# A change to a kernel

A Trainium2 kernel in raw Bass for eight cores. Each change is traced through the code before it is run; then its result is given, and at the end why.

## The inputs

From the reference program:

~~~python
D_MODEL = 2048
BATCH = 16
SEQ = 256
DEPTH = 1
DEC_BATCH = 4
DEC_SEQ = 2048
PAST_LEN = 256
GRID_W = 64
ATT_HEAD_DIM = 64
V_HEAD_DIM = 2 * ATT_HEAD_DIM
ATT_WIDTH = D_MODEL // 2
N_ATT_HEADS = ATT_WIDTH // V_HEAD_DIM
QK_WIDTH = N_ATT_HEADS * 2 * ATT_HEAD_DIM
SGU_WIDTH = D_MODEL // 2
SGU_GROUP_DIM = 128
N_SGU_GROUPS = SGU_WIDTH // SGU_GROUP_DIM
CHUNK = 128
MIX_WIDTH = ATT_WIDTH + SGU_WIDTH
IN_WIDTH = 2 * QK_WIDTH + ATT_WIDTH + 2 * SGU_WIDTH
D_FF = 4 * D_MODEL
Q_BLOCK = 128
ROPE_BASE = 10000.0
EPS = 1e-6
kernel_name = "hybrid_diffattn_sgu_dit_step"
def setup_inputs(seed: int = 0) -> dict:
    key = jax.random.key(seed)
    ks = jax.random.split(key, 24)
    f32 = jnp.float32
    nrm = lambda k, s, sc: jax.random.normal(k, s, f32) * sc
    L, D = DEPTH, D_MODEL
    return {
        "x_prompt": nrm(ks[0], (BATCH, SEQ, D), 1.0),
        "x_sample": nrm(ks[1], (DEC_BATCH, DEC_SEQ, D), 1.0),
        "cache_k": nrm(ks[2], (DEC_BATCH, L, PAST_LEN, N_ATT_HEADS, 2, ATT_HEAD_DIM), 1.0),
        "cache_v": nrm(ks[3], (DEC_BATCH, L, PAST_LEN, N_ATT_HEADS, V_HEAD_DIM), 1.0),
        "c": nrm(ks[4], (DEC_BATCH, D), 1.0),
        "c_ctx": nrm(ks[5], (D,), 1.0),
        "w_ada": nrm(ks[6], (L, D, 6 * D), 0.5 * D ** -0.5),
        "b_ada": nrm(ks[7], (L, 6 * D), 0.02),
        "norm1_w": 1.0 + nrm(ks[8], (L, D), 0.02),
        "norm2_w": 1.0 + nrm(ks[9], (L, D), 0.02),
        "w_in": nrm(ks[10], (L, D, IN_WIDTH), D ** -0.5),
        "q_norm_w": 1.0 + nrm(ks[11], (L, ATT_HEAD_DIM), 0.02),
        "k_norm_w": 1.0 + nrm(ks[12], (L, ATT_HEAD_DIM), 0.02),
        "lambda_q1": nrm(ks[13], (L, ATT_HEAD_DIM), 0.1),
        "lambda_k1": nrm(ks[14], (L, ATT_HEAD_DIM), 0.1),
        "lambda_q2": nrm(ks[15], (L, ATT_HEAD_DIM), 0.1),
        "lambda_k2": nrm(ks[16], (L, ATT_HEAD_DIM), 0.1),
        "subln_w": 1.0 + nrm(ks[17], (L, V_HEAD_DIM), 0.02),
        "sgu_norm_w": 1.0 + nrm(ks[18], (L, SGU_WIDTH), 0.02),
        "w_s": nrm(ks[19], (L, N_SGU_GROUPS, CHUNK, CHUNK), CHUNK ** -0.5),
        "b_s": 1.0 + nrm(ks[20], (L, N_SGU_GROUPS, CHUNK), 0.01),
        "w_o": nrm(ks[21], (L, MIX_WIDTH, D), MIX_WIDTH ** -0.5),
        "w_ff1": nrm(ks[22], (L, D, D_FF), D ** -0.5),
        "w_ff2": nrm(ks[23], (L, D_FF, D), D_FF ** -0.5),
    }
~~~

## The kernel

This version passes the check below. Parts that the changes do not touch are left out, as marked.

~~~python
import heapq
import math
from collections import deque
import numpy as np
import concourse.bass as bass
import concourse.mybir as mybir
from concourse.bass_utils import run_bass_kernel_spmd
F32 = mybir.dt.float32
BF16 = mybir.dt.bfloat16
AF = mybir.ActivationFunctionType
ALU = mybir.AluOpType
AX = mybir.AxisListType
D = 2048
# ... lines 14 to 17 left out
K = 1024
SB = 16512
# ... lines 20 to 30 left out
LAT = {"pe": 330.0, "act": 200.0, "dve": 150.0, "pool": 200.0}
class Node:
    __slots__ = ("eng", "dma", "sem", "val", "snap")
class Ev:
    __slots__ = ("done", "cbs")
    def __init__(self):
        self.done = False
        self.cbs = []
    def then(self, f):
        if self.done:
            f()
        else:
            self.cbs.append(f)
    def fire(self):
        self.done = True
        cbs, self.cbs = self.cbs, []
        for f in cbs:
            f()
class Pool:
    def __init__(self, S, items=()):
        self.S = S
# ... lines 52 to 54 left out
    def give(self, x):
        for r in self.want:
            if r[0] == "fix" and x in r[2]:
                r[2].discard(x)
                if not r[2]:
                    self.want.remove(r)
                    self.S.wake(r[3], None)
                return
        self.free.append(x)
        self.serve()
# ... lines 65 to 90 left out
class Sched:
    def __init__(self, nc):
        self.nc = nc
        self.eng = {"pe": nc.tensor, "act": nc.scalar, "dve": nc.vector, "pool": nc.gpsimd, "sp": nc.sync}
# ... lines 95 to 103 left out
        self.bank = [dict() for _ in range(8)]
# ... lines 105 to 110 left out
        self.seq = 0
# ... lines 112 to 121 left out
    def sbuf(self, name, shape, dt, off):
        h = self.nc.alloc_sbuf_tensor_at(name, list(shape), dt, offset=off)
        a = h[:]
        size = 2 if dt == BF16 else 4
        row = int(np.prod(shape[1:]))
        assert off % 32 == 0 and off + row * size <= SBEND, (name, off)
        self.tens[a.tensor.name] = ("s", off, row, size)
        return a
# ... lines 130 to 140 left out
        key = (ap.tensor.name, ap.offset, ap.ap)
# ... lines 142 to 162 left out
    def add(self, eng, fn, reads=(), writes=(), key=None, dr=(), dw=()):
        dma = key is not None
        deps = set()
        sr, sw, banks = [], [], set()
# ... lines 167 to 209 left out
        if dma and key in self.dlast:
# ... lines 211 to 231 left out
        wl = list(waits.items())
# ... lines 233 to 241 left out
        nd.eng = eng
# ... lines 243 to 279 left out
    def post(self, eng, cost, emit, lat, mode=None, nbytes=0, prio=None):
        ev = Ev()
        self.seq += 1
        heapq.heappush(self.q[eng], (self.prio if prio is None else prio, self.seq, ev, cost, emit, lat, mode, nbytes))
        self.backlog[eng] += cost
        self.at(0, lambda: self.dispatch(eng))
        return ev
# ... lines 287 to 289 left out
        _, _, ev, cost, emit, lat, mode, nbytes = heapq.heappop(self.q[eng])
# ... lines 291 to 335 left out
    def spawn(self, gen, prio):
        th = Thread()
        th.gen, th.prio, th.end = gen, prio, Ev()
        self.live += 1
        self.wake(th, None)
        return th.end
# ... lines 342 to 371 left out
            def one():
                n[0] -= 1
                if n[0] == 0:
                    self.wake(th, None)
# ... lines 376 to 384 left out
    def pick(self, costs):
        return min(costs, key=lambda e: max(self.until[e], self.now) + self.backlog[e] + costs[e])
    def is_ps(self, ap):
        return self.tens[ap.tensor.name][0] == "p"
    def mm(self, ops, mode="full", cost=None, prio=None):
        def fn(e):
            for o, l, r, st, sp in ops:
                ins = e.matmul(o, lhsT=l, rhs=r, start=st, stop=sp, skip_group_check=True)
            return ins
        if cost is None:
            cost = sum(count(o[2]) / 2.4 + 2.5 for o in ops) * 1.01
        return self.post("pe", cost, lambda: self.add("pe", fn, reads=[x for o in ops for x in (o[1], o[2])],
                                                      writes=[o[0] for o in ops]), LAT["pe"], mode=mode, prio=prio)
    def tr(self, ops, ident):
        def fn(e):
            for o, i in ops:
                ins = e.transpose(o, i, ident)
            return ins
        return self.post("pe", 57.0 * len(ops), lambda: self.add("pe", fn, reads=[o[1] for o in ops] + [ident],
                                                                 writes=[o[0] for o in ops]), LAT["pe"], mode="full")
    def cact(self, n, aps=0, accum=False):
        return (170 if n > 64 else 205) + 0.833 * n + 93 * aps + (190 if accum else 0)
    def cdve(self, aps, n, two=False, scal=0, accum=False):
# ... lines 408 to 416 left out
    def act(self, out, in_, func, bias=0.0, scale=1.0, accum=None):
        rd = [in_] + [x for x in (bias, scale) if not isinstance(x, float)]
        kw = {} if accum is None else {"accum_out": accum}
        return self.post("act", self.cact(count(in_), len(rd) - 1, accum is not None), lambda: self.add(
            "act", lambda e: e.activation(out=out, in_=in_, func=func, bias=bias, scale=scale, **kw),
            reads=rd, writes=[out] + ([accum] if accum is not None else [])), LAT["act"])
    def acts(self, ops, cost, table=()):
# ... lines 424 to 434 left out
    def tt(self, out, a, b, op, eng="dve"):
        if eng == "any":
            eng = self.pick({"dve": self.cdve((out, a, b), count(a), two=True), "pool": 150 + 2.5 * count(a)})
        cost = self.cdve((out, a, b), count(a), two=True) if eng == "dve" else 150 + 2.5 * count(a)
        return self.post(eng, cost, lambda: self.add(eng, lambda e: e.tensor_tensor(out=out, in0=a, in1=b, op=op),
                                                     reads=[a, b], writes=[out]), LAT[eng])
    def ts(self, out, a, s1, s2, op0, op1=ALU.bypass):
        rd = [a] + [x for x in (s1, s2) if x is not None and not isinstance(x, float)]
        kw = {} if s2 is None else {"op1": op1}
        return self.post("dve", self.cdve((out, a), count(a), scal=len(rd) - 1), lambda: self.add(
            "dve", lambda e: e.tensor_scalar(out=out, in0=a, scalar1=s1, scalar2=s2, op0=op0, **kw), reads=rd, writes=[out]), LAT["dve"])
    def affine(self, out, a, scale, bias):
        n = count(a)
        e = self.pick({"act": self.cact(n, 2 if bias is not None and scale is not None else 1), "dve": self.cdve((out, a), n, scal=2)})
        if scale is None:
            if e == "act":
                return self.act(out, a, AF.Identity, bias=bias)
            return self.ts(out, a, bias, None, ALU.add)
        if e == "act":
            if bias is None:
                return self.act(out, a, AF.Copy, scale=scale)
            return self.act(out, a, AF.Identity, bias=bias, scale=scale)
# ... lines 457 to 462 stand in the diff
        return self.post("dve", (140 + count(a)) / 0.96 + (85 if accum is not None else 0), lambda: self.add(
            "dve", lambda e: e.scalar_tensor_tensor(out=out, in0=a, scalar=s, in1=b, op0=op0, op1=op1, **kw),
            reads=rd, writes=[out] + ([accum] if accum is not None else [])), LAT["dve"])
    def copy(self, out, a, eng="any"):
        if eng == "any":
            eng = self.pick({"act": self.cact(count(a)), "dve": self.cdve((out, a), count(a))})
        if eng == "act":
            return self.act(out, a, AF.Copy)
        return self.post("dve", self.cdve((out, a), count(a)), lambda: self.add(
            "dve", lambda e: e.tensor_copy(out=out, in_=a), reads=[a], writes=[out]), LAT["dve"])
# ... lines 473 to 479 left out
    def load(self, out, src, key, cast=False, dr=(), prio=None, parts=1):
        if parts > 1:
# ... lines 482 to 484 left out
            def one():
                left[0] -= 1
                if not left[0]:
                    ev.fire()
# ... lines 489 to 491 left out
        eng = "pool" if cast else "sp"
# ... lines 493 to 495 left out
    def store(self, dst, in_, key, dw=(), prio=None, rows=128):
        nb = rows * count(in_) * (2 if in_.dtype == BF16 else 4)
        return self.post("sp", 450.0, lambda: self.add(
            "sp", lambda e: e.dma_start(out=dst, in_=in_), reads=[in_], key=key, dw=dw), 0, nbytes=nb, prio=prio)
    def turn(self, out, in_, key, sbuf_src=True, dr=(), prio=None):
        n = count(out)
        return self.post("sp", 300.0 + 1.7 * n, lambda: self.add(
            "sp", lambda e: e.dma_start_transpose(out=out, in_=in_), reads=[in_] if sbuf_src else [], writes=[out], key=key, dr=dr),
            0, nbytes=n * 256 * 2, prio=prio)
# ... lines 505 to 509 left out
def count(ap):
    return int(np.prod([n for _, n in ap.ap[1:]]))
def bview(ap, dims):
    return bass.AP(ap.tensor, ap.offset, [list(ap.ap[0])] + [list(d) for d in dims])
def flat(ap):
    n = len(ap.shape)
    if n == 2:
        return ap
    names = "abcd"[:n - 1]
    return ap.rearrange("p %s -> p (%s)" % (" ".join(names), " ".join(names)))
def build_program():
    nc = bass.Bass("TRN2", target_bir_lowering=False)
    def din(name, shape):
        return nc.dram_tensor(name, list(shape), F32, kind="ExternalInput").ap()
    def dout(name, shape):
        return nc.dram_tensor(name, list(shape), F32, kind="ExternalOutput").ap()
# ... lines 526 to 528 left out
    wa0 = din("wa0", [8, 128, 8192]); wa1 = din("wa1", [32, 128, 4096])
    bcol = din("bcol", [128, 4, 16, 2]); brow = din("brow", [16, 16, 32])
    nwc = din("nwc", [128, 2, 16, 2])
    wqkv = din("wqkv", [12, 128, 4096])
    wg = din("wg", [4, 128, 4096]); wu = din("wu", [8, 128, 2048]); wo = din("wo", [4, 128, 8192])
    wf1 = din("wf1", [32, 128, 4096]); wf2 = din("wf2", [32, 128, 4096])
    qkw = din("qkw", [128, 4, 64]); lamv = din("lamv", [128, 4, 64])
    sublnw = din("sublnw", [128, 128]); sgunw = din("sgunw", [128, 8])
# ... lines 537 to 544 left out
    def xrows(tt):
        return xp[tt * 128:(tt + 1) * 128, :] if tt < 4 else xs[(tt - 4) * 128:(tt - 3) * 128, :]
    def yrows(tt):
        return yp[tt * 128:(tt + 1) * 128, :] if tt < 4 else ys[(tt - 4) * 128:(tt - 3) * 128, :]
    S = Sched(nc)
    PS = S.psum("ps")
    PSB = PS.bitcast(BF16)
    banks = Pool(S, range(8))
    def bank(j):
        return PS[:, j * 512:(j + 1) * 512]
    def bank16(j):
        return PSB[:, j * 1024:(j + 1) * 1024]
# ... lines 557 to 562 left out
    identb = const("identb", [128, 128], BF16)
    scT = const("scT", [128, 16, 32], BF16)
    A1 = const("A1", [128, 16, 2]); S1 = const("S1", [128, 16, 2])
    A2 = const("A2", [128, 16, 2]); S2 = const("S2", [128, 16, 2])
    nw_t = const("nw_t", [128, 2, 16, 2]); bcol_t = const("bcol_t", [128, 4, 16, 2])
    sel_t = const("sel_t", [128, 2]); subw = const("subw", [128, 128]); sgw = const("sgw", [128, 8])
    qkw_t = const("qkw_t", [128, 4, 64])
    neglam = const("neglam", [128, 1]); epsc = const("epsc", [128, 1])
    gp = const("gp", [16, 4, 32])
    gsts = Pool(S, [const("gst%d" % i, [16, 32]) for i in range(2)])
    brs = [const("br%d" % i, [16, 32]) for i in range(2)]
    stats = Pool(S, [const("st%d" % i, [128, 8]) for i in range(24)])
    modc = const("modc", [128, 4, 2])
    assert o[0] <= 6 * K, o[0]
    cosq = S.sbuf("cosq", [128, 8, 64], BF16, SB + 6 * K); sinq = S.sbuf("sinq", [128, 8, 64], BF16, SB + 7 * K)
# ... lines 578 to 588 stand in the diff
    KT, QT, VV = [], [], []
    for i in range(2):
        b = b0 + i * SLOT
        KT.append(S.sbuf("KT%d" % i, [128, 22, 2, 128], BF16, b))
        QT.append(S.sbuf("QT%d" % i, [128, 12, 2, 128], BF16, b + 11264))
        VV.append(S.sbuf("VV%d" % i, [128, 22, 2, 130], BF16, b + 11264 + 6144))
    slot1 = b0 + SLOT
    z1 = b0 + 2 * SLOT
    p1 = z1 + 16 * K
    sqs = Pool(S, [S.sbuf("sq%d" % i, [128, 512], F32, z1 + i * 2048) for i in range(2)])
# ... lines 599 to 604 stand in the diff
    Ps = Pool(S)
    modl = S.sbuf("modl", [128, 256], F32, p1 + 12 * K)
# ... lines 607 to 623 stand in the diff
    def link(op, ev):
        op.then(ev.fire)
# ... lines 626 to 660 stand in the diff
        a = S.memset(scT, 0.0)
        yield S.act(cE_t, cT_t, AF.Exp, scale=-1.0)
        yield S.act(cE_t, cE_t, AF.Ln, bias=1.0)
# ... lines 664 to 686 stand in the diff
        yield ops + [ld]
        yield [S.tt(dst.rearrange("p t (h d) -> p t h d", h=2), bview(tab[:, 0, 0:1], ((32, n), (0, 2), (1, 32))),
                    bview(qkw_t[:, w, 0:1], ((0, n), (32, 2), (1, 32))), ALU.mult) for dst, n, w in ((cosk, 16, 2), (cosq, 8, 0))]
        yield S.load(tab, rsin, "tab", cast=False)
        for dst, n, w in ((sink, 16, 3), (sinq, 8, 1)):
            for hf in range(2):
                done.append(S.stt(dst[:, :, hf * 32:hf * 32 + 32], tab[:, 0:n, :], 2.0 * hf - 1.0,
                                  qkw_t[:, w:w + 1, hf * 32:hf * 32 + 32].to_broadcast([128, n, 32]), ALU.mult, ALU.mult))
        done.append(S.ts(subw, subw, 1.0 - LAM_INIT, None, ALU.mult))
        yield [S.tt(lam_p[:, j, :], lam_t[:, 2 * j, :], lam_t[:, 2 * j + 1, :], ALU.mult) for j in range(2)]
        st = yield stats
        yield S.red(st[:, 0:2], lam_p)
        yield S.act(st[:, 2:4], st[:, 0:2], AF.Exp)
        yield S.tt(neglam, st[:, 3:4], st[:, 2:3], ALU.subtract)
        yield S.ts(neglam, neglam, -LAM_INIT, None, ALU.add)
# ... lines 702 to 709 stand in the diff
        yield S.mm([(b[:, i * 2:i * 2 + 2], mod[:, i * 128:(i + 1) * 128], sel_t, i == 0, i == m - 1) for i in range(m)],
                   mode="f32", cost=110.0 * m)
        src = b[:, 0:2 * m].rearrange("p (k r) -> p k r", r=2)
        bc = bcol_t[:, 2 * which + ch, k0:k0 + m, :]
        A, B = (A1, S1) if which == 0 else (A2, S2)
        if ch == 0:
            yield S.tt(B[:, k0:k0 + m, :], src, bc, ALU.add)
        else:
            yield S.tt(modc[:, 0:m, :], src, bc, ALU.add)
            yield S.stt(A[:, k0:k0 + m, :], modc[:, 0:m, :], 1.0, nw_t[:, which, k0:k0 + m, :], ALU.add, ALU.mult)
    def ada0():
        yield [sc_ev, const_ev]
        for u in range(8):
# ... lines 723 to 731 stand in the diff
            if u % 2 == 1:
                mod_ev[u // 2].fire()
# ... lines 734 to 745 stand in the diff
    def early_tile(tt):
        yield [xnev[tt], ident_ev]
        src = xn[xnbuf[tt]]
        last = []
        for q in range(2):
            j = yield banks
            yield S.tr([(bank16(j)[:, i * 128:(i + 1) * 128], src[:, (q * 8 + i) * 128:(q * 8 + i + 1) * 128]) for i in range(8)], identb)
            c = S.copy(hT[:, q * 8:q * 8 + 8, tt * 128:(tt + 1) * 128], bank16(j).rearrange("p (k t) -> p k t", k=8))
            c.then(lambda j=j: banks.give(j))
            last.append(c)
# ... lines 756 to 790 stand in the diff
    QTev = [evs(6) for _ in range(4)]
    VVev = [evs(11) for _ in range(4)]
    proj_end, att_end, sc_end, av_done = evs(4), evs(5), evs(5), evs(5)
    outs = [t2s] + [t3s] * 3
    chains = {p: [] for p in range(4)}
    for e in (att_end, sc_end, av_done):
        e[4].fire()
    def chain_qk(b, kind, t0, p, op):
# ... lines 799 to 815 stand in the diff
        yield S.red(st, g8(sq))
# ... lines 817 to 831 stand in the diff
                    ops.append(S.tt(bview(kf[:, hf * 16:hf * 16 + 1], ((64, 8), (32, 2), (1, 16))),
# ... lines 833 to 856 stand in the diff
        ct, sn = (cosq, sinq) if kind == "q" else (cosk, sink)
        ops = [S.tt(bview(t1, ((256, 2), (64, 4), (1, 64))), bview(zn, ((256, 2), (64, 4), (1, 64))),
                    bview(ct[:, ti, :], ((64, 2), (0, 4), (1, 64))), ALU.mult, eng="any" if PO else "dve")]
        d3 = ((256, 2), (64, 4), (1, 32))
        for hf in range(2):
# ... lines 862 to 872 stand in the diff
        s = p % 2
        yield [op, att_end[p - 2 if p >= 2 else 4]]
        dst = VV[s][:, t0:t0 + 2, :, 0:128]
        v4 = lambda a: a.rearrange("p (t h d) -> p t h d", t=2, h=2)
        sv_rows = sv[t0 * 128:(t0 + 2) * 128, p * 256:(p + 1) * 256].rearrange("(t p) n -> p t n", p=128) if t0 < 4 else None
        if t0 < 4:
            vf = yield outs[p]
            yield S.copy(vf, bank(b))
            banks.give(b)
            yield S.copy(dst, v4(vf))
        else:
            yield S.copy(dst, v4(bank(b)))
            banks.give(b)
        VVev[p][t0 // 2].fire()
        if t0 < 4:
            S.store(sv_rows, vf.rearrange("p (t n) -> p t n", t=2), "sk").then(lambda: S.at(STORE_SLACK if p else 0.0, lambda: outs[p].give(vf)))
# ... lines 889 to 894 stand in the diff
                              "cv%d" % t, cast=True))
        kj = yield krs
        ops.append(S.load(kr[kj].rearrange("p (t n) -> p t n", t=2), ck[:, p * 256:(p + 1) * 256].rearrange("(t p) n -> p t n", p=128),
                          "ck", cast=True))
        yield ops
        VVev[p][10].fire()
        yield S.turn(KT[s][:, 20:22].rearrange("p t h n -> p (t h) n"), kr[kj], "kr%d" % kj)
        krs.give(kj)
        KTev[p][10].fire()
    def spawn_chain(b, kind, t0, p, op):
        g = chain_v(b, t0, p, op) if kind == "v" else chain_qk(b, kind, t0, p, op)
        chains[p].append(S.spawn(g, CH if p == 0 else 22))
    def proj_bank(W, kind, t0, p):
        b = yield banks
        for i in range(2):
            for k0 in range(0, 16, 4):
                op = S.mm([(bank(b)[:, i * 256:(i + 1) * 256], hts(kc, t0 + i), W[:, kc, :], kc == 0, kc == 15) for kc in range(k0, k0 + 4)])
# ... lines 912 to 967 stand in the diff
    ada_end, ada_mm_end = Ev(), Ev()
    def ada1():
        def row_sums(c, u, stores):
            yield stores
            yield gtok
            b = brs[u % 2]
            yield [S.load(b, brow[:, c * 8 + u, :], "br%d" % (u % 2)), S.load(gp, bass.AP(gpart.tensor, (c * 8 + u) * 2048, [[32, 16], [512, 4], [1, 32]]), "gp", dr=[("gp", c, u, r) for r in range(2)])]
            yield ROW_SLACK
            gst = yield gsts
            yield S.red(gst, bview(gp, ((1, 32), (32, 4))))
# ... lines 978 to 984 left out
        def tiles(i0, i1, w, name, m):
            nxt = S.load(flat(w), wa1[i0], name, cast=True, parts=4)
            for i in range(i0, i1):
# ... lines 988 to 991 left out
                j = yield banks
                yield ada_mm(w, bank(j), 256)
                if i < i1 - 1:
                    nxt = S.load(flat(w), wa1[i + 1], name, cast=True, parts=4)
                yield S.copy(m, bank(j)[:, 0:256])
                if chunk < 2:
                    yield from ada_cols(m, bank(j), 256, chunk, u * 2, 1)
                    banks.give(j)
                else:
                    banks.give(j)
# ... lines 1002 to 1008 stand in the diff
        ada_end.fire()
        yield wo_end
        yield h2raw
        yield from tiles(24, 32, g2w, "g2w", modf)
        yield ends
        link(gate_load(1, g2_t), g2_ev)
    att_ev = [evs(8) for _ in range(6)]
    Stok, Otok = Pool(S, [0]), Pool(S, [0])
    O = [bank(4), bank(5)]
    def finalize(h, q0, op):
        yield op
        st = yield stats
# ... lines 1021 to 1034 left out
        t0 = q0 // 128
# ... lines 1036 to 1039 left out
    def attention(p):
# ... lines 1041 to 1047 left out
        items = []
# ... lines 1049 to 1101 left out
            def one():
                left[0] -= 1
                if left[0] == 0:
                    Stok.give(0)
# ... lines 1106 to 1159 left out
        for n, (nb, t0) in enumerate(GORD):
# ... lines 1161 to 1182 left out
        ops = [S.load(flat(bs_t), bsb, "bsb")]
# ... lines 1184 to 1280 left out
        for tt in range(12):
# ... lines 1282 to 1287 left out
        for tt in range(12):
# ... lines 1289 to 1304 left out
        for tt in range(12):
# ... lines 1306 to 1331 left out
        st = yield stats
        sto = link(S.store(x1d[tt], xw[b], "x1d%d" % b, dw=[("x1", tt)]), x1_ev[tt])
        yield S.act(xm[j], xw[b], AF.Square, accum=st[:, 0:1])
# ... lines 1335 to 1375 left out
    def ff():
# ... lines 1377 to 1410 left out
        for rd in range(8):
            if rd == 0:
                seq = [(j, f, tb) for j in (0, 1) for f in range(2) for tb in (0, 1)] + [(j, f, 2) for j in (0, 1) for f in range(2)]
                seq += [(j, f, tb) for j in (2, 3) for f in range(2) for tb in range(3)]
            else:
                seq = [(j, f, tb) for j in range(4) for f in range(2) for tb in range(3)]
            last = {u[0]: i for i, u in enumerate(seq)}
            a_ev = {}
            for i, (j, f, tb) in enumerate(seq):
                k = ("1", rd, j)
                yield [wf_ev[k]] + ([h2_ev[tb]] if rd == 0 else [])
                W = wf_t[wfbuf[k]].rearrange("p (k n) -> p k n", k=16)
# ... lines 1423 to 1427 left out
                if last[j] == i:
                    op.then(lent[k].fire if k in lent else lambda k=k: wfs.give(wfbuf[k]))
            for nb in range(4):
                k = ("2", rd, nb)
                yield wf_ev[k]
                W = wf_t[wfbuf[k]].rearrange("p (k n) -> p k n", k=8)
                for tt in range(12):
                    if nb == 0 and tt % 4 == 0:
                        yield [a_ev[fc, tt // 4] for fc in range(8)]
                    b = yield banks
                    op = S.mm([(bank(b), aT[:, fc, tt * 128:(tt + 1) * 128], W[:, fc, :], fc == 0, fc == 7) for fc in range(8)])
# ... lines 1439 to 1457 stand in the diff
    for p in range(1, 4):
        S.spawn(proj(p), 30)
    for p in range(4):
        S.spawn(attention(p), 10)
    S.spawn(gates(), 32)
    S.spawn(small_loads(), 17)
# ... lines 1464 to 1474 left out
    S.wait_all_stores([k for k in S.dlast if k[:3] == "acc" or k[:2] == "sk"])
# ... lines 1476 to 1491 left out
def kernel(x_prompt, x_sample, cache_k, cache_v, c, c_ctx, w_ada, b_ada, norm1_w, norm2_w, w_in,
# ... lines 1493 to 1503 left out
    wa0 = np.stack([x for b in range(4) for x in (a_sc1[b], a_sh1[b])])
    wa1 = np.concatenate([_pack(wa[:, ch * D:(ch + 1) * D], 256) for ch in (3, 4, 2, 5)])
    qkv = [_pack(dperm(win[:, 0:1024]), 256), _pack(dperm(win[:, 1024:2048]), 256), _pack(win[:, 2048:3072], 256)]
# ... lines 1507 to 1549 left out
    outs = res.results
# ... lines 1551 to 1561 left out
~~~

## The check

Each version is built for the chip and then run in the instruction-level simulator with its race detector on. The run must end, and the outputs must be finite and agree with the reference within bounds. A version can fail by a data race, a semaphore race, a deadlock, NaN or inf, wrong values, a read of memory that it has not written, or a refusal by the build. The simulator fills memory that was never written with NaN and refuses most reads of bytes that still belong to an earlier tile.

## Change 1, to the kernel above

~~~diff
--- before.py
+++ after.py
@@ -457,6 +457,15 @@
         if bias is None:
             return self.ts(out, a, scale, None, ALU.mult)
         return self.ts(out, a, scale, bias, ALU.mult, ALU.add)
+    def scale(self, out, a, s):
+        n = count(a)
+        e = self.pick({"act": self.cact(n, 1), "dve": self.cdve((out, a), n, scal=1), "pool": 150 + 0.9 * n})
+        if e == "act":
+            return self.act(out, a, AF.Copy, scale=s)
+        if e == "dve":
+            return self.ts(out, a, s, None, ALU.mult)
+        return self.post("pool", 150 + 0.9 * n, lambda: self.add(
+            "pool", lambda e: e.tensor_scalar(out=out, in0=a, scalar1=s, scalar2=None, op0=ALU.mult), reads=[a, s], writes=[out]), LAT["pool"])
     def stt(self, out, a, s, b, op0, op1, accum=None):
         rd = [a, b] + ([s] if not isinstance(s, float) else [])
         kw = {} if accum is None else {"accum_out": accum}
@@ -578,11 +587,11 @@
     cosk = S.sbuf("cosk", [128, 16, 64], BF16, SB + 8 * K); sink = S.sbuf("sink", [128, 16, 64], BF16, SB + 10 * K)
     hT = S.sbuf("hT", [128, 16, NTOK], BF16, SB + 14 * K)
     h2T = hT
-    hO = S.sbuf("hO", [128, 16, 1024], BF16, SB + 62 * K)
+    hO = S.sbuf("hO", [128, 4, 16, 256], BF16, SB + 62 * K)
     def hts(kc, tt, n=1):
         if tt < 12:
             return hT[:, kc, tt * 128:(tt + n) * 128]
-        return hO[:, kc, (tt - 12) * 128:(tt - 12 + n) * 128]
+        return hO[:, (tt - 12) // 2, kc, (tt % 2) * 128:(tt % 2 + n) * 128]
     wring = [S.sbuf("wr%d" % i, [128, 16, 256], BF16, SB + (94 + 8 * i) * K) for i in range(3)]
     SLOT = 28864
     b0 = SB + 118 * K
@@ -599,6 +608,7 @@
     t1s = Pool(S, [S.sbuf("t1", [128, 512], F32, z1 + 4096)])
     t2s = Pool(S, [S.sbuf("t2", [128, 512], F32, z1 + 6144)])
     t3s = Pool(S, [S.sbuf("t3", [128, 512], F32, SB + 12 * K)])
+    t12 = Pool(S, [S.sbuf("t12_%d" % i, [128, 512], F32, z1 + 4096 + 2048 * i) for i in range(2)])
     kr = [S.sbuf("kr%d" % i, [128, 512], BF16, z1 + 8192 + i * 1024) for i in range(8)]
     krs = Pool(S, range(8))
     Pt = [S.sbuf("P%d" % i, [128, 2, 1024], BF16, p1 + i * 4096) for i in range(3)]
@@ -607,17 +617,32 @@
     ots = Pool(S, [S.sbuf("ot%d" % i, [128, 256], F32, p1 + (13 + i) * K) for i in range(2)])
     on = [S.sbuf("on%d" % i, [128, 256], BF16, p1 + 15 * K + i * 512) for i in range(4)]
     ons = Pool(S, range(4))
-    ada = [S.sbuf("ada%d" % i, [128, 16, 512], BF16, b) for i, b in enumerate((SB + 62 * K, SB + 78 * K, b0))]
-    adas = Pool(S, range(3))
-    xt = [S.sbuf("xt%d" % i, [128, D], F32, b) for i, b in enumerate((p1, p1 + 8 * K, slot1))]
-    xts = Pool(S, range(3))
-    xn = [S.sbuf("xn%d" % i, [128, D], BF16, slot1 + (8 + 4 * i) * K) for i in range(5)]
-    xns = Pool(S, range(5))
+    NPART = 6
+    ada = [S.sbuf("ada%d" % i, [128, 4, 512], BF16, b0 + i * 4 * K) for i in range(NPART)]
+    adas = Pool(S, range(NPART))
+    xt = [S.sbuf("xt%d" % i, [128, D], F32, b) for i, b in enumerate((SB + 86 * K, SB + 78 * K, slot1 + 17408, z1 + 4 * K, p1, p1 + 8 * K))]
+    xts = Pool(S, range(4))
+    xta, xtb, xtp = Pool(S), Pool(S), Pool(S)
+    xpool = [xts] * 12 + [xta, xtb, xta, xtb, xtb, xta, xta, xtp]
+    xn = [S.sbuf("xn%d" % i, [128, D], BF16, slot1 + i * 4 * K) for i in (2, 3, 0, 1)]
+    xns, xno = Pool(S, range(4)), Pool(S)
     mod0 = S.sbuf("mod0", [128, 512], F32, z1)
     cT_t = S.sbuf("cT_t", [128, 16, 2], F32, z1 + 2048)
     cE_t = S.sbuf("cE_t", [128, 16, 2], F32, z1 + 2048 + 128)
     lam_t = S.sbuf("lam_t", [128, 4, 64], F32, z1 + 2304)
     lam_p = S.sbuf("lam_p", [128, 2, 64], F32, z1 + 3328)
+    slices = [S.sbuf("wsl%d" % i, [128, 4, 256], BF16, b0 + 24 * K + i * 2048) for i in range(2)]
+    slcs = Pool(S, range(2))
+    OWN = range(0, 12, 2)
+    VU = [(1, "v", t) for t in (4, 6, 8, 10, 0, 2)] + [(0, "v", t) for t in OWN]
+    KU = [(0, "k", t) for t in (4, 6, 8, 10, 0, 2)] + [(0, "q", t) for t in (4, 6, 0, 2, 8, 10)]
+    where = {u: SB + (78 * K + i * 2048 if i < 4 else 62 * K + (i - 4) * 2048) for i, u in enumerate(VU)}
+    for i, u in enumerate(KU):
+        where[u] = p1 + i * 2048 if i < 8 else slot1 + (i - 8) * 2048
+    LATE = VU[:4] + KU[8:]
+    KN = KU
+    acc1 = {k: S.sbuf("ac_%d%s%d" % k, [128, 512], F32, b) for k, b in where.items()}
+    drained = {k: Ev() for k in where}
     tab = S.sbuf("tab", [128, 16, 32], F32, SB + 12 * K)
     def evs(n):
         return [Ev() for _ in range(n)]
@@ -626,35 +651,51 @@
         return op
     def rsqrt(out, in_, scale):
         return S.acts([(out, in_, AF.Ln, epsc[:, 0:1], scale), (out, out, AF.Exp, 0.0, -0.5)], 480.0)
-    EARLY = 6
     PO, RP, CH, NX, EG = 1, 20, 20, 18, 11
-    ada_ev, xev, xnev, raw_ev = [evs(4) for _ in range(8)], evs(20), evs(20), evs(EARLY)
-    mod_ev, h_ev = evs(4), evs(4)
+    ada_ev, xev, xnev, raw_ev = [evs(4) for _ in range(8)], evs(20), evs(20), evs(12)
+    mod_ev, h_ev = evs(4), [evs(3) for _ in range(4)]
     sc_ev, ident_ev, const_ev, tab_ev, lam_ev = Ev(), Ev(), Ev(), Ev(), Ev()
-    group_ev = {}
-    W0 = {k: Ev() for k in "qkv"}
+    own_x, ho_free, slot1_ev, wr2_ev, ada_out = Ev(), evs(4), Ev(), Ev(), Ev()
+    group_ev = {t: Ev() for t in range(12, 20, 2)}
+    W0 = {(k, b): Ev() for k in ("k0", "v0", "q0", "v1") for b in range(4)}
+    W0s = {}
     xbuf, xnbuf = {}, {}
+    adabuf = {}
     def loads0():
         def ada_load(u):
-            j = yield adas
-            adabuf[u] = j
             for i in range(4):
-                c = slice(i * 2048, (i + 1) * 2048)
-                link(S.load(flat(ada[j])[:, c], wa0[u][:, c], "big%d_%d" % (j, i), cast=True), ada_ev[u][i])
-        def w_load(i):
-            link(S.load(flat(wring[i]), wqkv[i], "wr%d" % i, cast=True, parts=4), W0["qkv"[i]])
-        yield from ada_load(0)
+                j = yield adas
+                adabuf[u, i] = j
+                link(S.load(flat(ada[j]), wa0[u][:, i * 2048:(i + 1) * 2048], "ad%d" % j, cast=True), ada_ev[u][i])
+        def w_load(k, b):
+            c = slice(b * 1024, (b + 1) * 1024)
+            src = wqkv[3 * int(k[1]) + "qkv".index(k[0])][:, c]
+            if k != "q0":
+                i = ("k0", "v0", "v1").index(k)
+                W0s[k, b] = wring[i][:, 4 * b:4 * b + 4, :], None
+                link(S.load(flat(wring[i])[:, c], src, "wr%d_%d" % (i, b), cast=True), W0[k, b])
+            else:
+                j = yield slcs
+                W0s[k, b] = slices[j], j
+                link(S.load(flat(slices[j]), src, "wsl%d" % j, cast=True), W0[k, b])
         link(S.load(identb, ident, "ident", cast=True), ident_ev)
-        yield from ada_load(1)
-        w_load(0)
-        yield from ada_load(2)
-        w_load(1)
-        for u in range(3, 8):
-            yield from ada_load(u)
-        adabuf_ev.fire()
-        w_load(2)
-    adabuf = {}
-    adabuf_ev = Ev()
+        plan = ["x0", "x1", "a0", "x2", "x3", "a1", "v0", "k0", "q0", "x4", "x5", "x6", "x7", "v1", "x8", "x9", "x10", "x11"]
+        for b in range(4):
+            for it in plan if b == 0 else ["a%d" % (2 * b), "a%d" % (2 * b + 1), "v1", "v0", "k0", "q0"]:
+                if it[0] == "x":
+                    yield from x_load(int(it[1:]), xts)
+                elif it[0] == "a":
+                    yield from ada_load(int(it[1:]))
+                else:
+                    yield from w_load(it, b)
+        ada_out.fire()
+        for tt in range(12, 20):
+            yield from x_load(tt, xpool[tt])
+    def x_load(tt, pool):
+        j = yield pool
+        xbuf[tt] = j
+        q = tt >= 2
+        link(S.load(xt[j], xrows(tt), "x%s%d" % ("q" if q else "", j), cast=q), xev[tt])
     def loads1():
         yield link(S.load(cT_t, cT, "cT"), Ev())
         S.memset(epsc, EPS)
@@ -664,23 +705,30 @@
         yield [a, S.act(cE_t, cE_t, AF.Exp, scale=-1.0)]
         yield link(S.tt(scT[:, :, 0:2], cT_t, cE_t, ALU.mult), sc_ev)
     def x_loads():
-        def one(tt):
-            j = yield xts
-            xbuf[tt] = j
-            q = tt >= EARLY
-            link(S.load(xt[j], xrows(tt), "x%s%d" % ("q" if q else "", j), cast=q), xev[tt])
-        for tt in range(2):
-            yield from one(tt)
         yield [S.load(bcol_t, bcol, "bcol"), S.load(nw_t, nwc, "nwc"), S.load(sel_t, selsum, "sel")]
         const_ev.fire()
-        for tt in range(2, EARLY):
-            yield from one(tt)
-        ops = [S.load(qkw_t, qkw, "qkw"), S.load(lam_t, lamv, "lamv"), S.load(subw, sublnw, "subw"), S.load(sgw, sgunw, "sgw"),
-               ]
+        yield xev[11]
+        ops = [S.load(qkw_t, qkw, "qkw"), S.load(lam_t, lamv, "lamv"), S.load(subw, sublnw, "subw"), S.load(sgw, sgunw, "sgw")]
         S.spawn(tables(ops), 28)
-        yield adabuf_ev
-        for tt in range(EARLY, 20):
-            yield from one(tt)
+        yield xnev[:12]
+        S.spawn(staging(), 12)
+        yield raw_ev
+        xno.give(0)
+        xno.give(1)
+        own_x.fire()
+    def staging():
+        xta.give(0)
+        yield [drained[k] for k in VU[:4]]
+        xtb.give(1)
+        yield [drained[k] for k in KU[:4]]
+        xtp.give(4)
+        yield [drained[k] for k in KU[4:8]]
+        xtp.give(5)
+        yield [drained[k] for k in KU[8:]]
+        xno.give(2)
+        xno.give(3)
+        yield xnev[12:20] + [group_ev[18]]
+        slot1_ev.fire()
     def tables(ops):
         done = []
         ld = S.load(tab, rcos, "tab", cast=False)
@@ -702,8 +750,8 @@
         stats.give(st)
         yield done
         tab_ev.fire()
-    def ada_mm(W, b, n, ks=range(16)):
-        return S.mm([(b[32 * (kc % 4):32 * (kc % 4) + 32, 0:n], scT[:, kc, :], W[:, kc, :], kc < 4, kc >= 12) for kc in ks],
+    def ada_mm(W, b, n, ks=range(16), k0=0):
+        return S.mm([(b[32 * (kc % 4):32 * (kc % 4) + 32, 0:n], scT[:, kc, :], W[:, kc - k0, :], kc < 4, kc >= 12) for kc in ks],
                     mode="col", cost=0.108 * n * len(ks))
     def ada_cols(mod, b, n, ch, k0, which):
         m = n // 128
@@ -723,9 +771,9 @@
             j = yield banks
             for i in range(4):
                 yield ada_ev[u][i]
-                op = ada_mm(ada[adabuf[u]], bank(j), 512, range(4 * i, 4 * i + 4))
+                op = ada_mm(ada[adabuf[u, i]], bank(j), 512, range(4 * i, 4 * i + 4), 4 * i)
+                op.then(lambda u=u, i=i: adas.give(adabuf[u, i]))
             yield op
-            adas.give(adabuf[u])
             yield S.copy(mod0, bank(j))
             yield from ada_cols(mod0, bank(j), 512, 1 if u % 2 == 0 else 0, (u // 2) * 4, 0)
             banks.give(j)
@@ -734,12 +782,15 @@
     def norm_x(tt):
         yield xev[tt]
         b = xbuf[tt]
-        j = yield xns
+        j = yield xns if tt < 12 else xno
         st = yield stats
         yield S.act(xn[j], xt[b], AF.Square, accum=st[:, 0:1])
         yield rsqrt(st[:, 1:2], st[:, 0:1], 1.0 / D)
-        yield S.affine(xn[j], xt[b], st[:, 1:2], None)
-        xts.give(b)
+        if tt >= 12:
+            yield S.scale(xn[j], xt[b], st[:, 1:2])
+        else:
+            yield S.affine(xn[j], xt[b], st[:, 1:2], None)
+        xpool[tt].give(b)
         stats.give(st)
         xnbuf[tt] = j
         xnev[tt].fire()
@@ -756,35 +807,33 @@
         xns.give(xnbuf[tt])
         yield last
         raw_ev[tt].fire()
-    def early_mod():
+    def early_mod(g):
         for b in range(4):
-            yield [mod_ev[b]] + raw_ev
-            ops = []
-            for t0, n, r in ((0, 4, 0), (4, EARLY - 4, 1)):
-                for kc in range(b * 4, b * 4 + 4):
-                    ops.append(S.affine(hts(kc, t0, n), hts(kc, t0, n), A1[:, kc, r:r + 1], S1[:, kc, r:r + 1]))
-            yield ops
-            h_ev[b].fire()
+            yield [mod_ev[b]] + raw_ev[4 * g:4 * g + 4]
+            r = 0 if g == 0 else 1
+            yield [S.affine(hts(kc, 4 * g, 4), hts(kc, 4 * g, 4), A1[:, kc, r:r + 1], S1[:, kc, r:r + 1]) for kc in range(b * 4, b * 4 + 4)]
+            h_ev[b][g].fire()
     def late_group(t0, n):
         yield xnev[t0:t0 + n] + [mod_ev[3]]
-        r = 0 if t0 < 4 else 1
         ends = []
+        m = 8 // n
         def out(j, k2, op):
             yield op
             ops = []
-            for kc in (2 * k2, 2 * k2 + 1):
-                c = (kc % 2) * n * 128
-                ops.append(S.affine(hts(kc, t0, n), bank16(j)[:, c:c + n * 128], A1[:, kc, r:r + 1], S1[:, kc, r:r + 1]))
+            for kc in range(m * k2, m * k2 + m):
+                c = (kc % m) * n * 128
+                ops.append(S.affine(hts(kc, t0, n), bank16(j)[:, c:c + n * 128], A1[:, kc, 1:2], S1[:, kc, 1:2]))
             yield ops
             banks.give(j)
-        for k2 in range(8):
+        yield ho_free[(t0 - 12) // 2]
+        for k2 in range(16 // m):
             j = yield banks
-            op = S.tr([(bank16(j)[:, (c * n + i) * 128:(c * n + i + 1) * 128], xn[xnbuf[t0 + i]][:, (2 * k2 + c) * 128:(2 * k2 + c + 1) * 128])
-                       for c in range(2) for i in range(n)], identb)
+            op = S.tr([(bank16(j)[:, (c * n + i) * 128:(c * n + i + 1) * 128], xn[xnbuf[t0 + i]][:, (m * k2 + c) * 128:(m * k2 + c + 1) * 128])
+                       for c in range(m) for i in range(n)], identb)
             ends.append(S.spawn(out(j, k2, op), EG))
         yield op
         for i in range(n):
-            xns.give(xnbuf[t0 + i])
+            xno.give(xnbuf[t0 + i])
         yield ends
         group_ev[t0].fire()
     KTev = [evs(11) for _ in range(4)]
@@ -799,17 +848,22 @@
         s = p % 2
         g8 = lambda a: a.rearrange("p (g d) -> p g d", d=64)
         yield op
-        z = bank(b)
+        key = (p, kind, t0)
+        kept = b is None
+        z = acc1[key] if kept else bank(b)
         sq = yield sqs
         st = yield stats
-        early = p > 0 and t0 >= 4
-        if p > 0 and t0 < 4:
+        early = kept or p > 0 and t0 >= 4
+        if kept:
+            yield S.act(sq, z, AF.Square)
+        elif p > 0 and t0 < 4:
             z = yield t1s
             yield [S.act(sq, bank(b), AF.Square), S.copy(z, bank(b))]
             banks.give(b)
         elif early:
             kj = yield krs
-            yield [S.act(sq, z, AF.Square), S.copy(kr[kj], z)]
+            zn = kr[kj]
+            yield [S.act(sq, z, AF.Square), S.copy(zn, z)]
             banks.give(b)
         else:
             yield S.act(sq, z, AF.Square)
@@ -817,15 +871,23 @@
         yield rsqrt(st, st, 1.0 / 64)
         rb = bview(st, ((1, 8), (0, 64)))
         if t0 < 4:
-            yield S.tt(g8(sq), g8(z), rb, ALU.mult)
-            if p > 0:
+            if kept:
+                sqs.give(sq)
+                yield S.tt(g8(z), g8(z), rb, ALU.mult)
+                sq = z
+            else:
+                yield S.tt(g8(sq), g8(z), rb, ALU.mult)
+            if kept:
+                pass
+            elif p > 0:
                 t1s.give(z)
             else:
                 banks.give(b)
             stats.give(st)
             kj = yield krs
+            zn = kr[kj]
             wi = 0 if kind == "q" else 2
-            ops = [S.tt(g8(kr[kj]), g8(sq), bview(qkw_t[:, wi, :], ((0, 8), (1, 64))), ALU.mult)]
+            ops = [S.tt(g8(zn), g8(sq), bview(qkw_t[:, wi, :], ((0, 8), (1, 64))), ALU.mult)]
             if kind == "k":
                 kf = yield outs[p]
                 for hf in range(2):
@@ -833,24 +895,49 @@
                                     bview(sq[:, hf * 32:hf * 32 + 1], ((64, 8), (16, 2), (1, 16))),
                                     bview(qkw_t[:, wi, hf * 32:hf * 32 + 1], ((0, 8), (16, 2), (1, 16))), ALU.mult))
             yield ops
-            sqs.give(sq)
+            if kept:
+                drained[key].fire()
+            else:
+                sqs.give(sq)
             if kind == "k":
                 S.store(sk[t0 * 128:(t0 + 2) * 128, p * 256:(p + 1) * 256].rearrange("(t p) n -> p t n", p=128),
                         kf.rearrange("p (t n) -> p t n", t=2), "sk").then(lambda: S.at(STORE_SLACK if p else 0.0, lambda: outs[p].give(kf)))
         else:
             sqs.give(sq)
-            if not early:
+            if kept:
                 kj = yield krs
-                yield S.tt(g8(kr[kj]), g8(z), rb, ALU.mult)
-                banks.give(b)
-            yield S.spawn(rope(kr[kj], kind, t0 - 4, rb if early else None), 23 if p else RP + (1 if kind == 'q' else 0))
+                out = kr[kj]
+                yield S.spawn(rope_in(z, kind, t0 - 4, rb, out, drained[key]), 18.4 + 0.1 * KU.index(key))
+                zn = out
+            else:
+                if not early:
+                    kj = yield krs
+                    zn = kr[kj]
+                    yield S.tt(g8(zn), g8(z), rb, ALU.mult)
+                    banks.give(b)
+                yield S.spawn(rope(zn, kind, t0 - 4, rb if early else None), 23 if p else RP + (1 if kind == 'q' else 0))
             stats.give(st)
         dst = QT[s] if kind == "q" else KT[s]
         yield att_end[p - 2 if p >= 2 else 4]
-        yield S.turn(dst[:, t0:t0 + 2].rearrange("p t h n -> p (t h) n"), kr[kj], "kr%d" % kj)
+        if p == 1:
+            yield slot1_ev
+        yield S.turn(dst[:, t0:t0 + 2].rearrange("p t h n -> p (t h) n"), zn, "kr%d" % kj)
         krs.give(kj)
         (QTev if kind == "q" else KTev)[p][t0 // 2].fire()
-    def rope(zn, kind, ti, rb=None):
+    def rope_in(z, kind, ti, rb, out, dead):
+        yield tab_ev
+        t2 = yield t12
+        ct, sn = (cosq, sinq) if kind == "q" else (cosk, sink)
+        d3 = ((256, 2), (64, 4), (1, 32))
+        yield [S.tt(bview(t2[:, hf * 32:hf * 32 + 1], d3), bview(z[:, 32 - hf * 32:33 - hf * 32], d3),
+                    bview(sn[:, ti, hf * 32:hf * 32 + 1], ((64, 2), (0, 4), (1, 32))), ALU.mult) for hf in range(2)]
+        z4 = bview(z, ((256, 2), (64, 4), (1, 64)))
+        yield S.tt(z4, z4, bview(ct[:, ti, :], ((64, 2), (0, 4), (1, 64))), ALU.mult, eng="pool")
+        yield S.tt(z, z, t2, ALU.add, eng="pool")
+        t12.give(t2)
+        yield S.tt(out.rearrange("p (g d) -> p g d", d=64), z.rearrange("p (g d) -> p g d", d=64), rb, ALU.mult)
+        dead.fire()
+    def rope(zn, kind, ti, rb=None, out=None, dead=None):
         yield tab_ev
         t1 = yield t1s
         t2 = yield t2s
@@ -862,11 +949,15 @@
             ops.append(S.tt(bview(t2[:, hf * 32:hf * 32 + 1], d3), bview(zn[:, 32 - hf * 32:33 - hf * 32], d3),
                             bview(sn[:, ti, hf * 32:hf * 32 + 1], ((64, 2), (0, 4), (1, 32))), ALU.mult))
         yield ops
+        if dead is not None:
+            dead.fire()
+        if out is None:
+            out = zn
         if rb is None:
-            yield S.tt(zn, t1, t2, ALU.add, eng="any")
+            yield S.tt(out, t1, t2, ALU.add, eng="any")
         else:
             yield S.tt(t1, t1, t2, ALU.add, eng="any")
-            yield S.tt(zn.rearrange("p (g d) -> p g d", d=64), t1.rearrange("p (g d) -> p g d", d=64), rb, ALU.mult)
+            yield S.tt(out.rearrange("p (g d) -> p g d", d=64), t1.rearrange("p (g d) -> p g d", d=64), rb, ALU.mult)
         t1s.give(t1)
         t2s.give(t2)
     def chain_v(b, t0, p, op):
@@ -889,6 +980,8 @@
     def cached(p):
         s = p % 2
         yield att_end[p - 2 if p >= 2 else 4]
+        if p == 1:
+            yield own_x
         ops = [S.memset(VV[s][:, :, :, 128:130], 1.0)]
         for t in range(2):
             ops.append(S.load(VV[s][:, 20 + t, :, 0:128], cv[t * 128:(t + 1) * 128, p * 256:(p + 1) * 256].rearrange("p (h d) -> p h d", d=128),
@@ -912,56 +1005,89 @@
         spawn_chain(b, kind, t0, p, op)
         return op
     w_free = Pool(S)
-    v0_end = Ev()
+    v_done = Ev()
+    def kept_bank(p, kind, t0, b, j, op):
+        key = (p, kind, t0)
+        a = acc1[key]
+        yield op
+        if b == 0:
+            yield S.copy(a, bank(j))
+            banks.give(j)
+        elif b < 3:
+            yield S.tt(a, a, bank(j), ALU.add)
+            banks.give(j)
+        elif kind != "v":
+            e = S.tt(a, a, bank(j), ALU.add)
+            e.then(lambda: banks.give(j))
+            chains[p].append(S.spawn(chain_qk(None, kind, t0, p, e), 18.5 + 0.1 * KU.index(key)))
+        else:
+            dst = VV[p][:, t0:t0 + 2, :, 0:128]
+            v4 = lambda x: x.rearrange("p (t h d) -> p t h d", t=2, h=2)
+            if t0 < 4:
+                vf = yield outs[p]
+                yield S.tt(vf, a, bank(j), ALU.add)
+                banks.give(j)
+                drained[key].fire()
+                yield S.copy(dst, v4(vf))
+                S.store(sv[t0 * 128:(t0 + 2) * 128, p * 256:(p + 1) * 256].rearrange("(t p) n -> p t n", p=128),
+                        vf.rearrange("p (t n) -> p t n", t=2), "sk").then(lambda: outs[p].give(vf))
+            else:
+                yield S.tt(dst, v4(a), v4(bank(j)), ALU.add)
+                banks.give(j)
+                drained[key].fire()
+            VVev[p][t0 // 2].fire()
     def proj0():
-        first = []
         for b in range(4):
-            yield [h_ev[b], W0["q"], W0["k"]]
             if b == 0:
-                for t0 in range(0, EARLY, 2):
-                    for k in range(2):
-                        j = yield banks
-                        first.append((j, k, t0))
-            for j, k, t0 in first:
-                op = S.mm([(bank(j)[:, i * 256:(i + 1) * 256], hts(kc, t0 + i), wring[k][:, kc, :], b == 0 and kc == 0 and i == 0, kc == 15)
-                           for i in range(2) for kc in range(b * 4, b * 4 + 4)])
-                if b == 3:
-                    spawn_chain(j, "qk"[k], t0, 0, op)
-        yield W0["v"]
+                seq = [(int(k[1]), k[0], t) for g in range(3) for k in ("k0", "q0", "v0", "v1") for t in (4 * g, 4 * g + 2)]
+                seq = [x for x in seq if x not in LATE] + LATE
+            else:
+                seq = VU + KU
+            for n, u in enumerate(seq):
+                p, kind, t0 = u
+                k = "%s%d" % (kind, p)
+                yield [h_ev[b][t0 // 4], W0[k, b]] + ([own_x] if b == 0 and u in LATE else [])
+                j = yield banks
+                W, sl = W0s[k, b]
+                op = S.mm([(bank(j)[:, i * 256:(i + 1) * 256], hts(kc, t0 + i), W[:, kc - 4 * b, :], kc == 4 * b, kc == 4 * b + 3)
+                           for i in range(2) for kc in range(4 * b, 4 * b + 4)])
+                S.spawn(kept_bank(p, kind, t0, b, j, op), 13)
+                if sl is not None and not any(x[1] == "q" for x in seq[n + 1:]):
+                    op.then(lambda sl=sl: slcs.give(sl))
         chains[0].append(S.spawn(cached(0), 21))
-        for t0 in range(0, EARLY, 2):
-            yield from proj_bank(wring[2], "v", t0, 0)
-        for t0 in range(EARLY, 20, 2):
-            g = max(x for x in group_ev if x <= t0)
-            yield group_ev[g]
-            for k, kind in enumerate("qkv"):
-                if kind == "q" and t0 >= 12:
-                    continue
-                op = yield from proj_bank(wring[k], kind, t0, 0)
-                if kind == "q" and t0 == 10:
-                    op.then(lambda: w_free.give(0))
-                if kind == "k" and t0 == 18:
-                    op.then(lambda: w_free.give(1))
-        op.then(v0_end.fire)
+        for t0 in range(12, 20, 2):
+            yield group_ev[t0]
+            for i, kv in enumerate(((0, "k"), (0, "v"), (1, "v"))):
+                op = yield from proj_bank(wring[i], kv[1], t0, kv[0])
+                if t0 == 18:
+                    op.then(lambda i=i: w_free.give(i) if i < 2 else v_done.fire())
         op.then(proj_end[0].fire)
+    def half_free(h):
+        yield [drained[k] for k in VU[4 * h + 4:4 * h + 8]] if h < 2 else xnev[12:17] if h == 2 else xnev[12:19]
+        ho_free[h].fire()
     ORD = "kqv"
     wev = {}
-    blocks = [(p, k) for p in range(1, 4) for k in ORD] + [(4, k) for k in range(4)]
+    blocks = [(1, "k"), (1, "q")] + [(p, k) for p in range(2, 4) for k in ORD] + [(4, k) for k in range(4)]
     for k in blocks:
         wev[k] = Ev()
     wslot = {}
     def w_loads():
+        def one(p, k, j):
+            wslot[p, k] = j
+            link(S.load(flat(wring[j]), wg[k] if p == 4 else wqkv[3 * p + "qkv".index(k)], "wr%d" % j, cast=True, parts=4), wev[p, k])
         for p, k in blocks:
             j = yield w_free
-            wslot[p, k] = j
-            link(S.load(flat(wring[j]), wg[k] if p == 4 else wqkv[3 * p + "qkv".index(k)], "wr%d" % j, cast=True, parts=4), wev[p, k])
+            one(p, k, j)
     def proj(p):
         yield [proj_end[p - 1]]
         chains[p].append(S.spawn(cached(p), 21))
         for k in ORD:
+            if (p, k) not in wev:
+                continue
             yield wev[p, k]
             j = wslot[p, k]
-            for t0 in (0, 4, 6, 2, 8, 10) + (() if k == "q" else (12, 14, 16, 18)):
+            seq = (0, 4, 6, 2, 8, 10) + (() if k == "q" else (12, 14, 16, 18))
+            for t0 in seq:
                 op = yield from proj_bank(wring[j], k, t0, p)
             op.then(lambda j=j: w_free.give(j))
         op.then(proj_end[p].fire)
@@ -1002,7 +1128,7 @@
                     stores = [S.store(gpart[chunk - 2, u, :, r, :], m[r::32, :], "gp%d" % r, dw=[("gp", chunk - 2, u, r)], rows=4) for r in range(2)]
                     ends.append(S.spawn(row_sums(chunk - 2, u, stores), 16))
                     yield stores
-        yield v0_end
+        yield v_done
         yield from tiles(0, 24, wring[2], "wr2", modl)
         ada_mm_end.fire()
         yield ends
@@ -1439,19 +1565,20 @@
                     S.spawn(out2(b, rd, nb, tt, op), 20)
                 op.then(lambda k=k: wfs.give(wfbuf[k]))
     nc.scalar.preload_act_table_set(LN_SET)
-    for g in (6, 8, 12, 16):
-        group_ev[g] = Ev()
     S.spawn(loads1(), 0)
     S.spawn(loads0(), 1)
     S.spawn(x_loads(), 2)
     S.spawn(ada0(), 3)
     for tt in range(20):
         S.spawn(norm_x(tt), NX)
-    for tt in range(EARLY):
+    for tt in range(12):
         S.spawn(early_tile(tt), 6)
-    S.spawn(early_mod(), 5)
-    for t0, n in ((6, 2), (8, 4), (12, 4), (16, 4)):
-        S.spawn(late_group(t0, n), 12)
+    for g in range(3):
+        S.spawn(early_mod(g), 5)
+    for t0 in range(12, 20, 2):
+        S.spawn(late_group(t0, 2), 12)
+    for h in range(4):
+        S.spawn(half_free(h), 12)
     S.spawn(proj0(), 14)
     S.spawn(w_loads(), 4)
     S.spawn(ada1(), 16)
~~~

### Trace

**Step 1. Hunks in order.**
- `scale`: new helper that may pick ScalarE, VectorE or GpSimd.
- `hO`: becomes four 8 KiB quarters; `hts` is re-indexed.
- `t12`: two 2 KiB buffers at z1+4096 and z1+6144.
- `ada` in six 4 KiB parts, `xt` in six buffers, `xn` in four, two `slices`, and `acc1`, 24 SBUF accumulators with their `drained` events.
- `loads0`, `x_loads`, `staging`: new load plan and hand-over of buffers.
- `ada_mm`, `ada0`, `norm_x`, `early_mod`, `late_group`: finer pieces.
- `chain_qk`: a kept path; `rope_in` is new; `rope` gains arguments.
- `cached`, `kept_bank`, `proj0`, `half_free`, `blocks`, `proj`: new projection order, with head pair 1's v done early.
- `ada1` waits `v_done`; the spawns change.

**Step 2. hO indexing.** For tt=13: quarter 0, column (13%2)*128=128. For tt=18, n=2: quarter 3, columns 0..256. Size is 4*16*256*2=32 KiB, as before. Groups of two start on even tiles, so no slice crosses a quarter. Closed by `range(12, 20, 2)`.

**Step 3. PSUM groups in proj0.** Per block b, start is `kc == 4 * b` and stop `kc == 4 * b + 3`, with i outermost. The start for i=1 clears the bank's written bits after i=0 has finished its four matmuls. The Trainium skill (PSUM) states that only bits are cleared, not data, so i=0's sums stay. Each block is evacuated and added in SBUF. In `ada_mm`, kc<4 starts in four distinct quadrants, and `kc - k0` runs 0..3 in a [128,4,512] part. Both are sound.

**Step 4. Operand legality.** `S.tt(a, a, bank(j))` has one PSUM input, on VectorE. The GpSimd multiply and add in `rope_in` use `z`, `t2` and `ct`, all SBUF. `scale` reads `xt` and a stats column, both SBUF. No GpSimd instruction touches PSUM.

**Step 5. x and accumulator overlays.** VU[:4] sit at 78K..86K, which is `xt[1]`; KU[8:] sit at slot1+0..8K, which is `xn[2]` and `xn[3]`. Both lists make up LATE and wait `own_x`, fired after all twelve `raw_ev`. VU[4:] fill 62K..78K, and `half_free(0)` and `(1)` wait for exactly those. Quarter 2 is `xt[1]`, used by tiles 13, 15, 16 and covered by `xnev[12:17]`. Quarter 3 is `xt[0]`, used by tiles 12, 14, 17, 18 and covered by `xnev[12:19]`. Tile 19 goes to p1 after KU[:4] drain. These hand-overs hold.

**Step 6. Slot 0.** `ada` fills b0..24K and the slices 24K..28K (28672 of 28864 bytes). VV[0] tiles 0..11 end at 17408+12*520=23648; `kept_bank` writes them in block 3, after `mod_ev[3]`, when every ada part is consumed. The memset of VV[0] columns 128:130 in `cached(0)` crosses the slices. Could it be emitted before the last q matmul? It is spawned after all block-3 groups are posted, at priority 21 against 14, but not on the last operation's event. Likely harmless; not closed by a wait.

**Step 7. Load plan liveness.** The q slices have two slots; block 2 needs slot 0, released by the last q of block 0, which needs `own_x`. That needs x0..x11, all earlier in the plan. No cycle appears. For pair 1, `slot1_ev` holds `krs` entries, but kept chains have the better priority numbers (18.5 to 19.6 against 22).

**Step 8. Scratch at SB+12K.** `kept_bank(1, "v", 0)` takes `outs[1]`, which is `t3s`, the same bytes as `tab`. Nothing there waits `tab_ev`. The tables start after `xev[11]`, while block 3 comes after roughly 30 MB of weight loads, so they should be finished. Only timing protects this.

**Step 9. Who owns z1+6144?** Three users exist: `t2s` with one buffer at z1+6144; `t12` item 1 at z1+4096+2048, the same address; and `outs = [t2s] + [t3s] * 3`, so pair 0's `kf` and `vf` also live there. The pools are separate, so possession of one says nothing about the other. Does an event keep them apart?

Block 3's KU order is k4, k6, k8, k10, k0, k2, q4, and so on. The k4 chain spawns `rope_in`, which takes t12 item 0; k6 takes item 1. In `rope_in` two VectorE products fill `t2`, then `yield S.tt(z4, ..., eng="pool")`, and only after that `S.tt(z, z, t2, ...)`. The GpSimd costs are 150+2.5*512=1430 each, so one rope occupies GpSimd about 2.9 us, and k4, k6, k8, k10 together about 12 us, with both t12 items nearly always held.

The k0 chain meanwhile needs neither a rope nor t12. It runs `kf = yield outs[p]`, granted at once from `t2s` once `vf` is stored, and issues two VectorE writes into kf[:, ...] at z1+6144. One PE group for k0 costs about 0.9 us, so k0 follows k10 closely. While ropes wait on GpSimd, VectorE has free time exactly for k0's lower-priority work.

**Step 10. Result of that overlap.** The products of k6 or k10 in `t2` are replaced by prompt key values before GpSimd adds them into `z`. The opposite order can also happen: rope data lands in `kf` before its store to `sk` is emitted. `add` takes reads and writes, and `sbuf` records byte offsets, so the accesses are presumably ordered against those already emitted. Its deciding lines are left out. Ordered accesses would give no race report, only stale ownership: the value is finite and wrong.

**Step 11. A second collision on the same bytes.** After `group_ev[12]`, pair 0's k12 chain spawns `rope`, taking `t1s` and `t2s`, at z1+4096 and z1+6144. About ten kept q/k chains, eight of them with ropes, need some 23 us of GpSimd. Nothing makes the k12 chain's `rope` wait for the `drained` of the kept q/k chains. Both t12 items then collide with t1 and t2.

**Step 12. Other places.** `modl` at p1+12K shares bytes with q4's accumulator, and `v_done` does not name its drain; many projections lie between. The release of `Ps` for the P tiles over p1 lies in left-out lines and cannot be judged.

**Step 13. Weighing.** The build should go through, with no cycle and no illegal operand found. The strongest fault is the double ownership of z1+4096 and z1+6144 by `t12` against `t1s`/`t2s`, in windows that the scheduler's own costs make wide. The expected outcome is finite but wrong keys. A lucky schedule that keeps every window apart is the way it could pass.

Verdict before the run: it gives wrong values (chance of passing: 24 in 100).

### Result

The version read memory that it had not written, or went out of bounds.

~~~text
RuntimeError: Attempt to read data for sbuf tensor wsl1_149 (id: 112) accessed memory that's potentially conflicting with
  - VV0_98 (line 123, 
~~~

## Trying a fix

Step 6: wsl1 fills b0+26624..28672, inside VV0; the message is cut after line 123. cached(0) must wait for the last q matmul. Steps 8, 9 and 11 name the same missing hand-over: rope_in must borrow t1s or t2s, and vf must wait tab_ev.

~~~diff
--- before.py
+++ after.py
@@ -609,5 +609,4 @@
     t2s = Pool(S, [S.sbuf("t2", [128, 512], F32, z1 + 6144)])
     t3s = Pool(S, [S.sbuf("t3", [128, 512], F32, SB + 12 * K)])
-    t12 = Pool(S, [S.sbuf("t12_%d" % i, [128, 512], F32, z1 + 4096 + 2048 * i) for i in range(2)])
     kr = [S.sbuf("kr%d" % i, [128, 512], BF16, z1 + 8192 + i * 1024) for i in range(8)]
     krs = Pool(S, range(8))
@@ -927,5 +926,6 @@
     def rope_in(z, kind, ti, rb, out, dead):
         yield tab_ev
-        t2 = yield t12
+        own = t2s if ti % 4 else t1s
+        t2 = yield own
         ct, sn = (cosq, sinq) if kind == "q" else (cosk, sink)
         d3 = ((256, 2), (64, 4), (1, 32))
@@ -935,5 +935,5 @@
         yield S.tt(z4, z4, bview(ct[:, ti, :], ((64, 2), (0, 4), (1, 64))), ALU.mult, eng="pool")
         yield S.tt(z, z, t2, ALU.add, eng="pool")
-        t12.give(t2)
+        own.give(t2)
         yield S.tt(out.rearrange("p (g d) -> p g d", d=64), z.rearrange("p (g d) -> p g d", d=64), rb, ALU.mult)
         dead.fire()
@@ -1026,4 +1026,5 @@
             if t0 < 4:
                 vf = yield outs[p]
+                yield tab_ev
                 yield S.tt(vf, a, bank(j), ALU.add)
                 banks.give(j)
@@ -1055,4 +1056,5 @@
                 if sl is not None and not any(x[1] == "q" for x in seq[n + 1:]):
                     op.then(lambda sl=sl: slcs.give(sl))
+        yield op
         chains[0].append(S.spawn(cached(0), 21))
         for t0 in range(12, 20, 2):
~~~

The q10 matmul of block 3 is the last reader of the slices, so the memset and cache loads of VV0 now follow it. rope_in holds one of t1 or t2 and waits for no further pool, so no cycle arises with rope, kf or vf. Of pool buffers, the tables take only one of the 24 `stats` entries. The remaining risk is a hidden overlay at p1, in the left-out release of Ps, or modl over an accumulator, kept apart by timing only. Chance of passing: 66 in 100.

The patched version passed the check.

The pass confirms that the patched lines together satisfy the check (not run on a chip). `yield op` cures the wsl1 fault by ordering. No run tested the `t1s`/`t2s` sharing or the `tab_ev` wait alone. Steps 8, 9 and 11 do not name the same hand-over: step 8 is about `tab` and `t3s` at SB+12K, steps 9 and 11 about `t12` and `t1s`/`t2s`. The patch gives up `proj0` posting ahead past block 3. It also ends the overlap of `rope_in` with `kf` on t2, which was the double ownership of step 9. `tab_ev` also holds pair 0's `vf`, which needs no such wait. `modl` over q4's accumulator remains kept apart by timing.

## Why change 1 failed

The check's rule decides: it refuses most reads of bytes that another tensor has taken, and this matmul's read of wsl1 is one of them. Before the change nothing short-lived lay under VV0: `ada[2]` ended at b0+16384, below 17408. A chip would likely be harmed (not run): `proj0` waits for `W0[k, b]` before posting, so the weight load comes before the write from `cached(0)`, and 1.0 or cached values can replace weights before the matmul reads them.

The trace in hindsight. Step 6 had the right place and dismissed it: "Likely harmless; not closed by a wait." It compared "priority 21 against 14", but `post` pushes onto `self.q[eng]`, so priorities rank work within one engine, and the `cv` loads go to "pool" while the matmuls sit in the PE queue. Posted was taken as emitted. The step also weighed the memset alone. VV0's tiles 20 and 21 start at b0+27808, so the `cv` loads overlap the second slice over 864 bytes. The address sum together with `lambda: self.add(` shows the missing order before any run; whether a read falls after the write depends on the schedule.

Steps 9 to 11 and 13 gave first rank to the double ownership of z1+4096 and z1+6144. The printed addresses support that overlap, but no run shows it failing, and the patched version no longer has it. Step 10 also named the wrong outcome for it: ordered accesses give no race report, but the check refuses most reads of bytes that another tensor has taken, so "the value is finite and wrong" does not follow. Step 9 counts three users of z1+6144 and leaves out `xt[3]`, which covers z1+4096 to z1+12288 for the early x tiles. Step 11's count is also off: KU holds twelve chains, not about ten, eight of them with ropes.

To carry over. When a change places a short-lived buffer under a later tensor in a builder that emits instructions at dispatch, check that every write of the later tensor to the shared bytes is ordered after the last reader's event, directly or through other events. Posting order or priority across different engine queues does not provide that order.
